# A change to a kernel

A Trainium2 kernel in Tile for eight cores. Each change is traced through the code before it is run; then its result is given, and at the end why.

## The inputs

From the reference program:

~~~python
D_MODEL = 1024
BATCH = 1
SEQ = 512
DEPTH = 1
HG_HEADS = 8
HG_DK = 128
HG_DV = 128
HG_WIDTH = HG_HEADS * HG_DK
HG_VWIDTH = HG_HEADS * HG_DV
HG_CHUNK = 64
NSA_HEADS = 16
NSA_KV = 4
NSA_GROUP = NSA_HEADS // NSA_KV
NSA_DH = 64
NSA_WIDTH = NSA_HEADS * NSA_DH
NSA_KVW = NSA_KV * NSA_DH
CMP_LEN = 32
CMP_STRIDE = 16
CMP_HIDDEN = 256
SEL_BLOCK = 64
SEL_TOPK = 16
WINDOW = 512
Q_BLOCK = 64
ROPE_THETA = 500000.0
ROPE_DIM = NSA_DH // 4
D_FF = 4 * D_MODEL
PLE_DIM = 256
EPS = 1e-6
NEG = -1e30
IN_SIZES = [HG_WIDTH, HG_WIDTH, HG_VWIDTH, HG_VWIDTH,
            NSA_WIDTH, 6 * NSA_KVW, 3 * NSA_HEADS,
            D_MODEL, D_MODEL]
N_IN = int(sum(IN_SIZES))
SPLIT_POINTS = [int(v) for v in np.cumsum(IN_SIZES)[:-1]]
kernel_name = "hybrid_hgrn2_nsa_sandwich_block"
_drawn_inputs = setup_float32
def setup_float32(seed: int = 0) -> dict:
    key = jax.random.key(0)
    k = jax.random.split(key, 24)
    f32 = jnp.float32
    nrm = lambda kk, shape, sc: jax.random.normal(kk, shape, f32) * sc
    gain = lambda kk, n: 1.0 + 0.05 * jax.random.normal(kk, (DEPTH, n), f32)
    return {
        "x": nrm(k[0], (BATCH, SEQ, D_MODEL), 1.0),
        "p": nrm(k[1], (DEPTH, BATCH, SEQ, PLE_DIM), 1.0),
        "w_in": nrm(k[2], (DEPTH, D_MODEL, N_IN), D_MODEL ** -0.5),
        "w_branch_a": nrm(k[3], (DEPTH, HG_VWIDTH, D_MODEL), HG_VWIDTH ** -0.5),
        "w_branch_b": nrm(k[4], (DEPTH, NSA_WIDTH, D_MODEL), NSA_WIDTH ** -0.5),
        "w_out": nrm(k[5], (DEPTH, D_MODEL, D_MODEL), D_MODEL ** -0.5),
        "norm_pre_mix": gain(k[6], D_MODEL),
        "norm_post_mix": gain(k[7], D_MODEL),
        "norm_pre_mlp": gain(k[8], D_MODEL),
        "norm_post_mlp": gain(k[9], D_MODEL),
        "hg_lb_logits": nrm(k[10], (DEPTH + 1, HG_WIDTH), 0.5),
        "hg_gnorm": gain(k[11], HG_DV),
        "cmp_pe_k": nrm(k[12], (DEPTH, CMP_LEN, NSA_DH), 0.1),
        "cmp_pe_v": nrm(k[13], (DEPTH, CMP_LEN, NSA_DH), 0.1),
        "cmp_wk1": nrm(k[14], (DEPTH, CMP_LEN * NSA_DH, CMP_HIDDEN), (CMP_LEN * NSA_DH) ** -0.5),
        "cmp_wk2": nrm(k[15], (DEPTH, CMP_HIDDEN, NSA_DH), CMP_HIDDEN ** -0.5),
        "cmp_wv1": nrm(k[16], (DEPTH, CMP_LEN * NSA_DH, CMP_HIDDEN), (CMP_LEN * NSA_DH) ** -0.5),
        "cmp_wv2": nrm(k[17], (DEPTH, CMP_HIDDEN, NSA_DH), CMP_HIDDEN ** -0.5),
        "w_up": nrm(k[18], (DEPTH, D_MODEL, D_FF), D_MODEL ** -0.5),
        "w_down": nrm(k[19], (DEPTH, D_FF, D_MODEL), D_FF ** -0.5),
        "w_ple": nrm(k[20], (DEPTH, PLE_DIM, D_MODEL), PLE_DIM ** -0.5),
        "w_ple_gate": nrm(k[21], (DEPTH, D_MODEL, D_MODEL), D_MODEL ** -0.5),
        "norm_ple": gain(k[22], D_MODEL),
    }
def setup_float32(seed=0):
    import zlib
    import numpy as np
    out = dict(_drawn_inputs(seed))
    spreads = {}
    factors = {'cmp_pe_k': 8.0}
    for name, (base, spread) in spreads.items():
        noise = np.random.default_rng([zlib.crc32(name.encode()), seed]).standard_normal(out[name].shape)
        drawn = base * np.exp(spread * noise) if base else spread * noise
        out[name] = jnp.asarray(drawn.astype(out[name].dtype))
    for name, factor in factors.items():
        out[name] = (out[name] * factor).astype(out[name].dtype)
    return out
def setup_inputs():
    return {k: jnp.asarray(v).astype(jnp.bfloat16) for k, v in setup_float32(0).items()}
~~~

## The kernel

This version passes the check below.

~~~python
import ml_dtypes
import numpy as np
from contextlib import ExitStack
import concourse.bass as bass
import concourse.tile as tile
from concourse import mybir
AF = mybir.ActivationFunctionType
OP = mybir.AluOpType
AX = mybir.AxisListType
BF = mybir.dt.bfloat16
F32 = mybir.dt.float32
I32 = mybir.dt.int32
U8 = mybir.dt.uint8
D = 1024
T = 512
TOK = 64
EPS = 1e-6
NEG = -1e30
CORES = ("core_a", "core_b", "hbm")
LEVELS = [256, 128, 64, 32, 16, 8, 4, 2, 1]
GROUPS = [list(range(8))]
KV = 454
def input_shard_spec():
    return {
        "x": (None, CORES, None),
        "p": (None, None, CORES, None),
        "w_in": (None, CORES, None),
        "hg_lb_logits": (None, CORES),
    }
def _tables():
    bf = ml_dtypes.bfloat16
    p = np.arange(128)
    ident = np.eye(128)
    sel = np.zeros((128, 2, 128))
    msk = np.zeros((128, 2, 128))
    for h in range(2):
        q = h * 64 + p % 64
        sel[p, h, q] = 1.0
        msk[:, h, :] = np.where(np.arange(128)[None, :] > q[:, None], NEG, 0.0)
    half = 8
    inv = (500000.0 ** (-np.arange(half) * 2.0 / 16)).astype(np.float32)
    ang = np.arange(T, dtype=np.float32)[None, :] * inv[:, None]
    cos, sin = np.cos(ang), np.sin(ang)
    c = np.ones((128, T))
    s = np.zeros((128, T))
    rot = np.zeros((128, 128))
    swap = np.zeros((128, 128))
    swap[p, (p + 64) % 128] = 1.0
    for b in range(2):
        for d in range(16):
            c[b * 64 + d] = cos[d % 8]
            s[b * 64 + d] = sin[d % 8]
        for d in range(8):
            rot[b * 64 + d + 8, b * 64 + d] = -1.0
            rot[b * 64 + d, b * 64 + d + 8] = 1.0
    cm = np.zeros((128, 4, 32))
    valid = np.zeros((128, 4))
    for i in range(4):
        tt = i * 128 + p
        cm[:, i, :] = np.where(16 * np.arange(32)[None, :] + 31 <= tt[:, None], 0.0, NEG)
        valid[:, i] = tt >= 31
    ones = np.full((128, 128), 1.0 / 1024)
    ss, tt = p[:, None], p[None, :]
    dec = []
    for L in LEVELS[2:]:
        same = (ss // (2 * L)) == (tt // (2 * L))
        sp, tp = ss % (2 * L), tt % (2 * L)
        dec.append(same & np.where(tp >= L, (sp >= L) & (sp <= tp), (sp > tp) & (sp < L)))
    dec += [ss <= tt, ss > tt, np.ones((128, 128))]
    main = np.concatenate([ident, ones], axis=1).astype(bf)
    rest = np.concatenate([sel.reshape(128, -1), msk.reshape(128, -1), rot, swap, cm.reshape(128, -1), valid]
                          + dec + [c, s], axis=1).astype(bf)
    masks = np.zeros((128, 7, 64), np.uint8)
    ss, tt = (p % 64)[:, None], np.arange(64)[None, :]
    for n, L in enumerate(LEVELS[3:]):
        same = (ss // (2 * L)) == (tt // (2 * L))
        masks[:, n, :] = same & ((ss // L) % 2 == 0) & ((tt // L) % 2 == 1)
    masks[:, 6, :] = ss == tt
    return main, rest, masks
def _weave(*gens):
    live = [list(g) for g in gens]
    first = live[0]
    while first in live:
        for g in list(live):
            for _ in range(g[1]):
                if next(g[0], "end") == "end":
                    live.remove(g)
                    break
def kernel(tc, ins, outs):
    nc = tc.nc
    out = outs[0]
    main_np, rest_np, mask_np = _tables()
    main_d = nc.inline_tensor(main_np, name="tbl_main")
    rest_d = nc.inline_tensor(rest_np, name="tbl_rest")
    mask_d = nc.inline_tensor(mask_np, name="tbl_mask")
    w_in = ins["w_in"][0]
    with ExitStack() as st:
        cst = st.enter_context(tc.tile_pool(name="cst", bufs=1))
        per = st.enter_context(tc.tile_pool(name="per", bufs=1))
        tmpl = st.enter_context(tc.tile_pool(name="tmpl", bufs=2))
        sml = st.enter_context(tc.tile_pool(name="sml", bufs=2))
        big = st.enter_context(tc.tile_pool(name="big", bufs=1))
        early = st.enter_context(ExitStack())
        wk = early.enter_context(tc.tile_pool(name="wk", bufs=1))
        tmp = early.enter_context(tc.tile_pool(name="tmp", bufs=2))
        sm = early.enter_context(tc.tile_pool(name="sm", bufs=2))
        stgs = early.enter_context(ExitStack())
        stg = stgs.enter_context(tc.tile_pool(name="stg", bufs=1, side="right"))
        sp_ = [sm]
        ps = st.enter_context(tc.tile_pool(name="ps", bufs=1, space=bass.MemoryType.PSUM))
        def psum(shape, dt=F32, tag="ps", bufs=6):
            return ps.tile(shape, dt, name=tag, tag=tag, bufs=bufs)
        sync = nc.sync
        x_own = wk.tile([64, D], BF, name="x_own")
        sync.dma_start(out=x_own[:], in_=ins["x"][0])
        st_a = stg.tile([128, 5, 8, 128], BF, name="st_a")
        st_f = st_a[:].rearrange("p j s f -> p (j s f)")
        main = cst.tile([128, 256], BF, name="main")
        nc.scalar.dma_start(out=main[:], in_=main_d[:, :])
        nr0 = cst.tile([8, 128], BF, name="nr0")
        sync.dma_start(out=nr0[:], in_=ins["norm_pre_mix"][0, :].rearrange("(k p) -> k p", p=128))
        sync.dma_start(out=st_f[:, 0:2048], in_=w_in[:, 0:2048])
        st_k = stg.tile([128, 1584], BF, name="st_k")
        sync.dma_start(out=st_k[:], in_=w_in[:, 5120:6704])
        nrm = cst.tile([34, 128], BF, name="nrm")
        st_g = stg.tile([128, 2, 8, 128], BF, name="st_g")
        rest = cst.tile([128, rest_np.shape[1]], BF, name="rest")
        masks = cst.tile([128, 7, 64], U8, name="masks")
        gw = cst.tile([128, 128], BF, name="gw")
        pe_t = wk.tile([32, 128], BF, name="pe_t")
        w1 = wk.tile([128, 32, 256], BF, name="w1")
        w2k = wk.tile([128, 2, 2, 64], BF, name="w2k")
        w2v = wk.tile([128, 2, 64], BF, name="w2v")
        p_own = wk.tile([64, 256], BF, name="p_own")
        w_ple = wk.tile([128, 2, D], BF, name="w_ple")
        def gated(dep, t_, src):
            flat, d = t_, dep
            while len(flat.shape) > 2:
                flat = flat[:, 0]
            while len(d.shape) > 2:
                d = d[:, 0]
            nc.vector.tensor_copy(flat[0:1, 0:1], d[0:1, 0:1])
            sync.dma_start(out=t_, in_=src)
        def bigload(dep, pool, src, bufs):
            t_ = pool.tile([128, 4096], BF, name="big", tag="big", bufs=bufs)
            v = t_[:].rearrange("p (a b) -> p a b", a=src.shape[1])
            if dep is None:
                sync.dma_start(out=v, in_=src)
            else:
                gated(dep, v, src)
            return v
        def rows(name, r):
            return ins[name][0].rearrange("(k p) n -> p k n", p=128)[:, r * 4:(r + 1) * 4, :]
        NB1 = 4
        ident, ones = main[:, 0:128], main[:, 128:256]
        o = [0]
        def take(n):
            a = rest[:, o[0]:o[0] + n]
            o[0] += n
            return a
        sel = take(256).rearrange("p (h q) -> p h q", h=2)
        msk = take(256).rearrange("p (h q) -> p h q", h=2)
        rot = take(128)
        swap = take(128)
        cmask = take(128).rearrange("p (i n) -> p i n", i=4)
        valid = take(4)
        dec = take(1280).rearrange("p (n t) -> p n t", t=128)
        rope = take(1024)
        def rsqrt(dst, x, n, np_=128):
            sm = sp_[0]
            def small(nm, dt=F32):
                return sm.tile([128, n], dt, name=f"rs_{nm}{n}")[0:np_]
            h, y, b = small("h"), small("y"), small("b", I32)
            nc.vector.tensor_scalar(h, x, -0.5, None, OP.mult)
            nc.vector.tensor_single_scalar(b, x.bitcast(I32), 1, OP.logical_shift_right)
            nc.vector.tensor_scalar(y.bitcast(I32), b, -1.0, float(0x5F3759DF), OP.mult, OP.add)
            for it in range(2):
                t1 = small("t")
                nc.vector.tensor_tensor(t1, y, y, OP.mult)
                nc.vector.tensor_tensor(t1, t1, h, OP.mult)
                d_ = dst if it == 1 else y
                nc.vector.scalar_tensor_tensor(d_, t1, 1.5, y, OP.add, OP.mult)
        ssq = sm.tile([64, 1], F32, name="ssq")
        junk = stg.tile([64, D], BF, name="junk")
        nc.scalar.activation(junk[:], x_own[:], AF.Square, accum_out=ssq[:])
        xv = sm.tile([64, 1], F32, name="xv")
        nc.vector.tensor_scalar(xv[:], ssq[:], 1.0 / D, EPS, OP.mult, OP.add)
        rs = sm.tile([64, 1], F32, name="rs0")
        rsqrt(rs[:], xv[:], 1, 64)
        xs = stg.tile([64, D], BF, name="xs")
        nc.vector.tensor_scalar(xs[:], x_own[:], rs[:], None, OP.mult)
        pn = psum([128, 8], BF)
        nc.tensor.transpose(pn[:], nr0[:], ident[0:8, 0:8])
        nw0 = cst.tile([128, 8], F32, name="nw0")
        nc.vector.tensor_copy(nw0[:], pn[:])
        pt = psum([128, 8, TOK], BF)
        for k in range(8):
            nc.tensor.transpose(pt[:, k, :], xs[:, k * 128:(k + 1) * 128], ident[0:64, 0:64])
        uo = stg.tile([128, 8, TOK], BF, name="uo")
        nc.vector.tensor_tensor(uo[:], pt[:], nw0[:].unsqueeze(2).to_broadcast([128, 8, TOK]), OP.mult)
        gated(uo[:], st_f[:, 2048:5120], w_in[:, 2048:5120])
        sync.dma_start(out=rest[:], in_=rest_d[:, :])
        sync.dma_start(out=masks[:], in_=mask_d[:, :, :])
        sync.dma_start(out=gw[:], in_=ins["hg_gnorm"][:].partition_broadcast(128))
        norm_names = ["norm_post_mix", "norm_pre_mlp", "norm_post_mlp", "norm_ple"]
        for n, nm in enumerate(norm_names):
            nc.scalar.dma_start(out=nrm[n * 8:(n + 1) * 8, :], in_=ins[nm][0, :].rearrange("(k p) -> k p", p=128))
        nc.scalar.dma_start(out=nrm[32:34, :], in_=ins["hg_lb_logits"][:, :])
        pn = psum([128, 34], BF)
        nc.tensor.transpose(pn[:], nrm[:], ident[0:34, 0:34])
        nw = cst.tile([128, 34], F32, name="nw")
        nc.vector.tensor_copy(nw[:], pn[:])
        st_v = stg.tile([128, 8, KV], BF, name="st_v")
        for h in range(2):
            dv = st_v[:].rearrange("p (g h) c -> p g h c", h=2)[:, :, h, :]
            sv = st_k[:, 0:1536].rearrange("p (t g d) -> p g t d", t=6, g=4)
            for at, ty, n in ((0, 0, 3), (192, 4, 1), (256, 2, 2), (384, 5, 1)):
                nc.vector.tensor_copy(dv[:, :, at:at + 64 * n].rearrange("p g (t d) -> p g t d", d=64), sv[:, :, ty:ty + n, :])
        nc.vector.tensor_copy(st_v[:, :, 448:454].rearrange("p s (t j) -> p s t j", j=2),
                              st_k[:, 1536:1584].rearrange("p (t s j) -> p s t j", t=3, j=2))
        wqf = wk.tile([128, 8, 2, 128], BF, name="wqf")
        wig = wk.tile([128, 8, 3, 128], BF, name="wig")
        wkv = wk.tile([128, 8, KV], BF, name="wkv")
        wgg = wk.tile([128, 8, 2, 128], BF, name="wgg")
        uT = wk.tile([128, 8, 8, TOK], BF, name="uT")
        with tc.collective(replica_groups=GROUPS, shared_outs=[wqf[:], wig[:], wkv[:], wgg[:], uT[:]], sems=5) as cc:
            s0, s1, s2, s3, s4 = cc.sems
            pj = "R p j S f -> S p R j f"
            i0 = cc.remote_dma_broadcast_einops(wqf[:], st_a[:, 0:2], remote_sem=s0, rearrange=pj)
            i4 = cc.remote_dma_broadcast_einops(uT[:], uo[:], remote_sem=s4, repeat="R p k f -> S p k R f")
            i2 = cc.remote_dma_broadcast_einops(wkv[:], st_v[:], remote_sem=s2, rearrange="R p S f -> S p R f")
            i1 = cc.remote_dma_broadcast_einops(wig[:], st_a[:, 2:5], remote_sem=s1, rearrange=pj)
            cc.wait_inc(s0, i0, acquire=[wqf[:]])
            cc.wait_inc(s4, i4, acquire=[uT[:]])
            cc.wait_inc(s2, i2, acquire=[wkv[:]])
            cc.wait_inc(s1, i1, acquire=[wig[:]])
            gated(st_a[:, 4], w1[0:64], ins["cmp_wk1"][0].rearrange("(l d) h -> d l h", d=64))
            sync.dma_start(out=w1[64:128], in_=ins["cmp_wv1"][0].rearrange("(l d) h -> d l h", d=64))
            sync.dma_start(out=pe_t[:, 0:64], in_=ins["cmp_pe_k"][0])
            sync.dma_start(out=pe_t[:, 64:128], in_=ins["cmp_pe_v"][0])
            for s_ in range(2):
                sync.dma_start(out=w2k[:, :, s_, :], in_=ins["cmp_wk2"][0].rearrange("(h p) d -> p h d", p=128))
            sync.dma_start(out=w2v[:], in_=ins["cmp_wv2"][0].rearrange("(h p) d -> p h d", p=128))
            sync.dma_start(out=p_own[:], in_=ins["p"][0, 0])
            sync.dma_start(out=st_g[:].rearrange("p j s f -> p (j s f)"), in_=w_in[:, 6704:8752])
            sync.dma_start(out=w_ple[:], in_=ins["w_ple"][0].rearrange("(k p) n -> p k n", p=128))
            i3 = cc.remote_dma_broadcast_einops(wgg[:], st_g[:], remote_sem=s3, rearrange=pj)
            cc.wait_inc(s3, i3, acquire=[wgg[:]])
        stgs.close()
        mid = st.enter_context(tc.tile_pool(name="mid", bufs=1, side="right", reuse_waits="tile"))
        lbd = sm.tile([128, 1], F32, name="lbd")
        nc.vector.tensor_tensor(lbd[:], nw[:, 32:33], nw[:, 33:34], OP.subtract)
        lbt = sm.tile([128, 1], F32, name="lbt")
        nc.scalar.activation(lbt[:], lbd[:], AF.Tanh, scale=0.5)
        lbA = cst.tile([128, 1], F32, name="lbA")
        lbB = cst.tile([128, 1], F32, name="lbB")
        lbN = cst.tile([128, 1], F32, name="lbN")
        nc.vector.tensor_scalar(lbA[:], lbt[:], 0.25, 0.75, OP.mult, OP.add)
        nc.vector.tensor_scalar(lbB[:], lbt[:], -0.25, 0.25, OP.mult, OP.add)
        nc.vector.tensor_scalar(lbN[:], lbB[:], -1.0, None, OP.mult)
        at_d = wk.tile([128, 4, 128], BF, name="at_d")
        nc.gpsimd.memset(at_d[:], 0.0)
        cd = wk.tile([128, 4, 64], BF, name="cd")
        nc.gpsimd.memset(cd[:], 0.0)
        kcT = wk.tile([128, T + 16], BF, name="kcT")
        nc.gpsimd.memset(kcT[:, T:], 0.0)
        vblk = wk.tile([64, 128], BF, name="vblk")
        nc.gpsimd.memset(vblk[:], 0.0)
        def proj(lhs):
            pp = psum([128, T])
            for k in range(8):
                nc.tensor.matmul(pp[:], lhs(k), uT[:, k].rearrange("p r f -> p (r f)"), start=(k == 0), stop=(k == 7))
            return pp
        pf = proj(lambda k: wqf[:, k, 1, :])
        thf = wk.tile([128, T], F32, name="thf")
        nc.scalar.activation(thf[:], pf[:], AF.Tanh, scale=0.5)
        pq = proj(lambda k: wqf[:, k, 0, :])
        thq = wk.tile([128, T], F32, name="thq")
        nc.scalar.activation(thq[:], pq[:], AF.Tanh, scale=0.5)
        lgf = wk.tile([128, T], F32, name="lgf")
        nc.scalar.activation(lgf[:], thf[:], AF.Ln, bias=lbA[:], scale=lbB[:])
        lhi = wk.tile([128, T], BF, name="lhi")
        nc.vector.tensor_copy(lhi[:], lgf[:])
        llo = wk.tile([128, T], BF, name="llo")
        nc.vector.tensor_tensor(llo[:], lgf[:], lhi[:], OP.subtract)
        kh = wk.tile([128, T], BF, name="kh")
        nc.vector.tensor_scalar(kh[:], thf[:], lbN[:], lbB[:], OP.mult, OP.add)
        qh = wk.tile([128, T], BF, name="qh")
        nc.vector.scalar_tensor_tensor(qh[:], thq[:], 1.0, pq[:], OP.add, OP.mult)
        def roped(pp, scale, nm):
            raw = wk.tile([128, T], BF, name=f"raw_{nm}")
            nc.scalar.activation(raw[:], pp[:], AF.Copy, scale=scale)
            pr = psum([128, T])
            nc.tensor.matmul(pr[:], rot, raw[:], start=True, stop=True)
            a = tmp.tile([128, T], BF, name="rp_a", bufs=1)
            nc.vector.tensor_tensor(a[:], raw[:], rope[:, 0:T], OP.mult)
            b = tmp.tile([128, T], BF, name="rp_b", bufs=1)
            nc.vector.tensor_tensor(b[:], pr[:], rope[:, T:2 * T], OP.mult)
            r = wk.tile([128, T], BF, name=f"rp_{nm}")
            nc.vector.tensor_tensor(r[:], a[:], b[:], OP.add)
            return raw, r
        _, kA = roped(proj(lambda k: wkv[:, k, 128:256]), 1.0, "k")
        lT = wk.tile([128, 2, 4, 128], BF, name="lT")
        for h, src in enumerate((lhi, llo)):
            ptl = psum([128, 4, 128], BF)
            for i in range(4):
                nc.tensor.transpose(ptl[:, i, :], src[:, i * 128:(i + 1) * 128], ident)
            nc.vector.tensor_copy(lT[:, h], ptl[:])
        pkc = proj(lambda k: wkv[:, k, 0:128])
        nc.scalar.activation(kcT[:, 0:T], pkc[:], AF.Copy)
        pkB = psum([128, T])
        nc.tensor.matmul(pkB[:], swap, kA[:], start=True, stop=True)
        kB = wk.tile([128, T], BF, name="kB")
        nc.scalar.activation(kB[:], pkB[:], AF.Copy)
        qraw, qr = roped(proj(lambda k: wig[:, k, 2, :]), 0.125, "q")
        v_i = wk.tile([128, 4, 128], BF, name="v_i")
        v_s = wk.tile([128, 4, 128], BF, name="v_s")
        gs = wk.tile([128, 4, 128], F32, name="gs")
        g6 = wk.tile([128, 4, 6], F32, name="g6")
        gwf = cst.tile([128, 128], F32, name="gwf")
        CQ = 0.5 * 128 ** -0.5
        nc.vector.tensor_scalar(gwf[:], gw[:], 0.5 * 0.5 * CQ, None, OP.mult)
        zg = per.tile([128, 8, 2, TOK], BF, name="zg")
        msg_g = per.tile([128, 8, 2, TOK], BF, name="msg_g")
        msg = per.tile([128, 8, 2, TOK], BF, name="msg")
        def gen_tok():
            for i in range(4):
                pt = psum([128, 390])
                lw = [uT[:, k, 2 * i:2 * i + 2, :].rearrange("p r f -> p (r f)") for k in range(8)]
                for k in range(8):
                    nc.tensor.matmul(pt[:, 0:256], lw[k], wig[:, k, 0:2, :].rearrange("p j f -> p (j f)"), start=(k == 0), stop=(k == 7))
                for k in range(8):
                    nc.tensor.matmul(pt[:, 256:390], lw[k], wkv[:, k, 320:454], start=(k == 0), stop=(k == 7))
                nc.vector.tensor_copy(v_i[:, i, :], pt[:, 0:128])
                nc.scalar.activation(v_s[:, i, :], pt[:, 256:384], AF.Copy)
                tg = tmp.tile([128, 128], F32, name="tg")
                nc.scalar.activation(tg[:], pt[:, 128:256], AF.Tanh, scale=0.5)
                nc.vector.scalar_tensor_tensor(gs[:, i, :], tg[:], 1.0, pt[:, 128:256], OP.add, OP.mult)
                t6 = sm.tile([128, 6], F32, name="t6")
                nc.scalar.activation(t6[:], pt[:, 384:390], AF.Tanh, scale=0.5)
                nc.vector.tensor_scalar(g6[:, i, :], t6[:], 0.25, 0.25, OP.mult, OP.add)
                yield
            nc.gpsimd.tensor_tensor(gs[:], gs[:], gwf[:].unsqueeze(1).to_broadcast([128, 4, 128]), OP.mult)
        def gen_gates():
            for j in range(2):
                pg = proj(lambda k: wgg[:, k, j, :])
                nc.scalar.activation(msg_g[:, :, j, :], pg[:].rearrange("p (s t) -> p s t", s=8), AF.Tanh, scale=0.5)
                yield
        def gen_hgrn():
            at_o = wk.tile([128, 6, 128], BF, name="at_o")
            def diag(zq, zk, n):
                pd = psum([128, 4, 64])
                for i in range(4):
                    for b in range(2):
                        c = slice(i * 128 + b * 64, i * 128 + b * 64 + 64)
                        nc.tensor.matmul(pd[b * 64:b * 64 + 64, i, :], zk[:, c], zq[:, c], start=True, stop=True)
                nc.vector.copy_predicated(cd[:], masks[:, n, :].unsqueeze(1).to_broadcast([128, 4, 64]), pd[:])
            def scores(L):
                n = LEVELS.index(L)
                pdd = psum([128, 4, 128])
                for i in range(4):
                    if L >= 128:
                        tabs = [(i, 7 if (i * 128 // L) % 2 else 8)]
                        if L == 256 and i in (0, 3):
                            tabs.append((1 if i == 0 else 2, 9))
                    else:
                        tabs = [(i, n - 2)]
                    ops = [(a, w, h) for a, w in tabs for h in range(2)]
                    for m, (a, w, h) in enumerate(ops):
                        nc.tensor.matmul(pdd[:, i, :], lT[:, h, a, :], dec[:, w, :], start=(m == 0), stop=(m == len(ops) - 1))
                e = tmp.tile([128, T], BF, name="lv_e")
                nc.scalar.activation(e[:], pdd[:].rearrange("p a b -> p (a b)"), AF.Exp)
                z = tmp.tile([128, T], BF, name="lv_z")
                v4 = lambda a: a.rearrange("p (n h l) -> p n h l", h=2, l=L)
                ev, zv, qv, kv = v4(e[:]), v4(z[:]), v4(qh[:]), v4(kh[:])
                nc.vector.tensor_tensor(zv[:, :, 1, :], ev[:, :, 1, :], qv[:, :, 1, :], OP.mult)
                nc.vector.tensor_tensor(zv[:, :, 0, :], ev[:, :, 0, :], kv[:, :, 0, :], OP.mult)
                return z
            def apply(L, z):
                n = LEVELS.index(L)
                if L == 256:
                    po = psum([128, 2, 256])
                    for s_ in range(2):
                        nc.tensor.matmul(po[:, s_, :], z[:, s_ * 128:(s_ + 1) * 128], z[:, 256:512], start=True, stop=True)
                    nc.vector.tensor_copy(at_o[:, 0:4, :].rearrange("p a b -> p (a b)"), po[:].rearrange("p a b -> p (a b)"))
                elif L == 128:
                    po = psum([128, 2, 128])
                    for s_ in range(2):
                        nc.tensor.matmul(po[:, s_, :], z[:, s_ * 256:s_ * 256 + 128], z[:, s_ * 256 + 128:s_ * 256 + 256], start=True, stop=True)
                    nc.vector.tensor_copy(at_o[:, 4:6, :], po[:])
                elif L == 64:
                    po = psum([64, 4, 64])
                    for i in range(4):
                        nc.tensor.matmul(po[:, i, :], z[:, i * 128:i * 128 + 64], z[:, i * 128 + 64:i * 128 + 128], start=True, stop=True)
                    nc.vector.tensor_copy(at_d[0:64, :, 64:128], po[:])
                else:
                    diag(z, z, n - 3)
            diag(qh, kh, 6)
            prev = None
            for L in LEVELS:
                z = scores(L)
                yield
                if prev:
                    apply(*prev)
                    yield
                prev = (L, z)
            apply(*prev)
            for b in range(2):
                nc.vector.tensor_copy(at_d[b * 64:b * 64 + 64, :, b * 64:b * 64 + 64], cd[b * 64:b * 64 + 64])
            yield
            off = {(0, 2): 0, (0, 3): 1, (1, 2): 2, (1, 3): 3, (0, 1): 4, (2, 3): 5}
            po = psum([128, 4, 128], tag="acc", bufs=2)
            for i in range(4):
                for s_ in range(i + 1):
                    a = at_d[:, i, :] if s_ == i else at_o[:, off[(s_, i)], :]
                    nc.tensor.matmul(po[:, i, :], a, v_i[:, s_, :], start=(s_ == 0), stop=(s_ == i))
            yield
            ss4 = sm.tile([128, 4], F32, name="ss4")
            for i in range(4):
                junk2 = tmp.tile([128, 128], BF, name="junk2")
                nc.scalar.activation(junk2[:], po[:, i, :], AF.Square, accum_out=ss4[:, i:i + 1])
            yield
            xv4 = sm.tile([128, 4], F32, name="xv4")
            nc.vector.tensor_scalar(xv4[:], ss4[:], CQ * CQ / 128, EPS, OP.mult, OP.add)
            rs4 = sm.tile([128, 4], F32, name="rs4")
            rsqrt(rs4[:], xv4[:], 4)
            ya = wk.tile([128, 4, 128], BF, name="ya")
            for i in range(4):
                nc.vector.scalar_tensor_tensor(ya[:, i, :], po[:, i, :], rs4[:, i:i + 1], gs[:, i, :], OP.mult, OP.mult)
            yield
            pt = psum([128, T], BF)
            for i in range(4):
                nc.tensor.transpose(pt[:, i * 128:(i + 1) * 128], ya[:, i, :], ident)
            nc.vector.tensor_copy(msg[:, :, 0, :], pt[:].rearrange("p (s t) -> p s t", s=8))
        pcT = wk.tile([64, 4, 128], BF, name="pcT")
        def gen_cmp():
            pp = psum([128, 32], BF)
            nc.tensor.transpose(pp[:], pe_t[:], ident[0:32, 0:32])
            peT = wk.tile([128, 32], BF, name="peT")
            nc.vector.tensor_copy(peT[:], pp[:])
            blk = wk.tile([128, 32, 32], BF, name="blk")
            kc2 = kcT[:].rearrange("p (n l) -> p l n", l=16)
            for r in range(2):
                nc.gpsimd.tensor_tensor(blk[:, 16 * r:16 * r + 16, :], kc2[:, :, r:32 + r],
                                        peT[:, 16 * r:16 * r + 16].unsqueeze(2).to_broadcast([128, 16, 32]), OP.add)
            yield
            hx = wk.tile([128, 4, 32], F32, name="hx")
            for hh in range(2):
                ph = [psum([128, 32]) for _ in range(2)]
                for l in range(32):
                    for kv in range(2):
                        nc.tensor.matmul(ph[kv][:], w1[kv * 64:(kv + 1) * 64, l, hh * 128:(hh + 1) * 128],
                                         blk[kv * 64:(kv + 1) * 64, l, :], start=(l == 0), stop=(l == 31), skip_group_check=True)
                for kv in range(2):
                    nc.vector.tensor_copy(hx[:, kv * 2 + hh, :], ph[kv][:])
                yield
            hx2 = wk.tile([128, 4, 32], F32, name="hx2")
            nc.vector.tensor_tensor(hx2[:], hx[:], hx[:], OP.mult)
            nc.vector.tensor_scalar(hx2[:], hx2[:], 0.044715, 1.0, OP.mult, OP.add)
            nc.vector.tensor_tensor(hx2[:], hx2[:], hx[:], OP.mult)
            hth = wk.tile([128, 4, 32], F32, name="hth")
            nc.scalar.activation(hth[:], hx2[:], AF.Tanh, scale=0.7978845608028654)
            nc.vector.tensor_scalar(hx[:], hx[:], 0.5, None, OP.mult)
            yield
            hgk = wk.tile([128, 2, 32], BF, name="hgk")
            nc.vector.scalar_tensor_tensor(hgk[:], hth[:, 0:2], 1.0, hx[:, 0:2], OP.add, OP.mult)
            hgv = wk.tile([128, 2, 2, 32], BF, name="hgv")
            for s_ in range(2):
                nc.vector.scalar_tensor_tensor(hgv[:, :, s_, :], hth[:, 2:4], 1.0, hx[:, 2:4], OP.add, OP.mult)
            pk = psum([128, 32])
            for hh in range(2):
                nc.tensor.matmul(pk[:], w2k[:, hh].rearrange("p a b -> p (a b)"), hgk[:, hh, :],
                                 start=(hh == 0), stop=(hh == 1))
            kcmp = wk.tile([128, 32], BF, name="kcmp")
            nc.vector.tensor_copy(kcmp[:], pk[:])
            pv = psum([64, 64])
            for hh in range(2):
                nc.tensor.matmul(pv[:], hgv[:, hh].rearrange("p a b -> p (a b)"), w2v[:, hh, :],
                                 start=(hh == 0), stop=(hh == 1))
            nc.vector.tensor_copy(vblk[0:32, 0:64], pv[0:32, :])
            nc.vector.tensor_copy(vblk[32:64, 64:128], pv[32:64, :])
            yield
            psc = [psum([128, 4, 32]) for _ in range(2)]
            for i in range(4):
                for j in range(2):
                    nc.tensor.matmul(psc[j][:, i, :], qraw[64 * j:64 * j + 64, i * 128:(i + 1) * 128], kcmp[64 * j:64 * j + 64, :],
                                     start=True, stop=True)
            sc = wk.tile([128, 4, 2, 32], F32, name="sc")
            for j in range(2):
                nc.vector.tensor_tensor(sc[:, :, j, :], psc[j][:], cmask, OP.add)
            mx = sm.tile([128, 8], F32, name="mx8")
            sc8 = sc[:].rearrange("p i j n -> p (i j) n")
            nc.vector.tensor_reduce(mx[:], sc8, AX.X, OP.max)
            nc.vector.tensor_tensor(sc8, sc8, mx[:].unsqueeze(2).to_broadcast([128, 8, 32]), OP.subtract)
            nc.scalar.activation(sc8, sc8, AF.Exp)
            yield
            rsum = sm.tile([128, 8], F32, name="rsum8")
            nc.vector.tensor_reduce(rsum[:], sc8, AX.X, OP.add)
            cf = sm.tile([128, 8], F32, name="cf8")
            nc.vector.reciprocal(cf[:], rsum[:])
            cf42 = cf[:].rearrange("p (i j) -> p i j", j=2)
            nc.vector.tensor_tensor(cf42, cf42, g6[:, :, 0:2], OP.mult)
            nc.vector.tensor_tensor(cf42, cf42, valid.unsqueeze(2).to_broadcast([128, 4, 2]), OP.mult)
            pcm = wk.tile([128, 4, 64], BF, name="pcm")
            nc.vector.tensor_tensor(pcm[:].rearrange("p i (j n) -> p (i j) n", j=2), sc8,
                                    cf[:].unsqueeze(2).to_broadcast([128, 8, 32]), OP.mult)
            ppc = psum([64, 4, 128], BF)
            for i in range(4):
                nc.tensor.transpose(ppc[:, i, :], pcm[:, i, :], ident)
            nc.vector.tensor_copy(pcT[:], ppc[:])
        def gen_att():
            def soft(i, ty):
                nk = (i + 1) * 128
                pbs, rsm = [], sm.tile([128, 2], F32, name="rsm", bufs=3)
                for j in range(2):
                    hs = slice(64 * j, 64 * j + 64)
                    kr = kA if j == ty else kB
                    pS = psum([128, T])
                    nc.tensor.matmul(pS[:, 0:nk], qr[hs, i * 128:(i + 1) * 128], kr[hs, 0:nk], start=True, stop=False)
                    for h in range(2):
                        nc.tensor.matmul(pS[:, i * 128:nk], sel[hs, h, :], msk[hs, h, :], start=False, stop=(h == 1))
                    nm = sm.tile([128, 1], F32, name="nm", bufs=4)
                    nc.vector.tensor_reduce(nm[:], pS[:, 0:nk], AX.X, OP.max, negate=True)
                    pb = tmp.tile([128, T], BF, name="pb", bufs=6)
                    nc.scalar.activation(pb[:, 0:nk], pS[:, 0:nk], AF.Exp, bias=nm[:], accum_out=rsm[:, j:j + 1])
                    pbs.append(pb)
                return i, ty, pbs, rsm
            def trans(i, ty, pbs, rsm):
                nk = (i + 1) * 128
                coef = sm.tile([128, 2], F32, name="coef", bufs=3)
                nc.vector.reciprocal(coef[:], rsm[:])
                nc.vector.tensor_tensor(coef[:], coef[:], g6[:, i, 2 + 2 * ty:4 + 2 * ty], OP.mult)
                pT = psum([128, 8, 128], BF)
                for j in range(2):
                    nc.vector.tensor_scalar(pbs[j][:, 0:nk], pbs[j][:, 0:nk], coef[:, j:j + 1], None, OP.mult)
                    for kt in range(i + 1):
                        nc.tensor.transpose(pT[:, j * (i + 1) + kt, :], pbs[j][:, kt * 128:(kt + 1) * 128], ident)
                pTs = tmp.tile([128, 8, 128], BF, name="pTs")
                n2 = 2 * (i + 1)
                if ty == 0:
                    nc.vector.tensor_copy(pTs[:, 0:n2, :], pT[:, 0:n2, :])
                else:
                    nc.scalar.activation(pTs[:, 0:n2, :], pT[:, 0:n2, :], AF.Copy)
                return i, ty, pTs
            ybs = {}
            def av(i, ty, pTs):
                if ty == 0:
                    ybs[i] = psum([128, 128], tag="acc", bufs=2)
                yb = ybs[i]
                for j in range(2):
                    for kt in range(i + 1):
                        nc.tensor.matmul(yb[64 * j:64 * j + 64, :], v_s[:, kt, ty * 64:(ty + 1) * 64], pTs[:, j * (i + 1) + kt, :],
                                         start=(ty == 0 and kt == 0), stop=False, skip_group_check=True)
                if ty == 1:
                    nc.tensor.matmul(yb[:], vblk[:], pcT[:, i, :], start=False, stop=True, skip_group_check=True)
                    nc.scalar.activation(msg[:, 2 * i:2 * i + 2, 1, :], yb[:].rearrange("p (s t) -> p s t", s=2), AF.Copy)
            units = [(i, ty) for i in (0, 1, 2, 3) for ty in range(2)]
            a, b = [], []
            for u in units + [None, None]:
                if u:
                    a.append(soft(*u))
                    yield
                if len(a) > (1 if u else 0):
                    b.append(trans(*a.pop(0)))
                    yield
                if len(b) > (1 if u else 0):
                    av(*b.pop(0))
                    yield
            while b:
                av(*b.pop(0))
                yield
        def gen_own():
            pxo = psum([128, 8, TOK], BF)
            for k in range(8):
                nc.tensor.transpose(pxo[:, k, :], x_own[:, k * 128:(k + 1) * 128], ident[0:64, 0:64])
            nc.vector.tensor_copy(hT[:], pxo[:])
            yield
            ppo = psum([128, 2, TOK], BF)
            for k in range(2):
                nc.tensor.transpose(ppo[:, k, :], p_own[:, k * 128:(k + 1) * 128], ident[0:64, 0:64])
            pT_own = wk.tile([128, 2, TOK], BF, name="pT_own")
            nc.vector.tensor_copy(pT_own[:], ppo[:])
            yield
            ppw = psum([128, 8, TOK])
            for n in range(8):
                for k in range(2):
                    nc.tensor.matmul(ppw[:, n, :], w_ple[:, k, n * 128:(n + 1) * 128], pT_own[:, k, :], start=(k == 0), stop=(k == 1))
            nc.scalar.activation(pw[:], ppw[:], AF.Copy)
        hT = per.tile([128, 8, TOK], F32, name="hT")
        pw = per.tile([128, 8, TOK], F32, name="pw")
        hg = gen_hgrn()
        wa, wb, wo = [], [], []
        def gen_load():
            for r in range(2):
                wa.append(bigload(w_ple[:] if r == 0 else None, big, rows("w_branch_a", r), NB1))
                yield
            for r in range(2):
                wb.append(bigload(None, big, rows("w_branch_b", r), NB1))
                yield
            for r in range(2):
                wo.append(bigload(None, mid, rows("w_out", r), 3))
                yield
        ld = gen_load()
        for _ in ld:
            pass
        _weave((gen_tok(), 1), (hg, 1))
        _weave((gen_cmp(), 1), (hg, 1))
        _weave((gen_own(), 1), (hg, 1))
        _weave((gen_gates(), 1), (hg, 1))
        zy = per.tile([128, 8, 2, TOK], BF, name="zy")
        with tc.collective(replica_groups=GROUPS, shared_outs=[zg[:]], sems=1) as cc:
            (r_,) = cc.sems
            inc = cc.remote_dma_broadcast_einops(zg[:], msg_g[:], remote_sem=r_, rearrange="R p S j f -> S p R j f")
            cc.wait_inc(r_, inc, acquire=[zg[:]])
        _weave((gen_att(), 1), (hg, 1))
        for _ in hg:
            pass
        with tc.collective(replica_groups=GROUPS, shared_outs=[zy[:]], sems=1) as cc:
            (r_,) = cc.sems
            inc = cc.remote_dma_broadcast_einops(zy[:], msg[:], remote_sem=r_, rearrange="R p S j f -> S p R j f")
            cc.wait_inc(r_, inc, acquire=[zy[:]])
        early.close()
        sp_[0] = sml
        late = st.enter_context(tc.tile_pool(name="late", bufs=1, reuse_waits="tile"))
        big2 = st.enter_context(tc.tile_pool(name="big2", bufs=1, reuse_waits="tile"))
        wup_src = ins["w_up"][0].rearrange("(k p) n -> p k n", p=128)
        NB2 = 12
        wup = [bigload(None, big2, wup_src[:, :, c * 512:(c + 1) * 512], NB2) for c in range(8)]
        wdn = [bigload(None, big2, rows("w_down", r), NB2) for r in range(8)]
        wpg = [bigload(None, big, rows("w_ple_gate", r), NB1) for r in range(2)]
        def gemm_half(w, rhs, half):
            pp_ = psum([128, 4, TOK])
            for n in range(4):
                c = (half * 4 + n) * 128
                for k in range(8):
                    nc.tensor.matmul(pp_[:, n, :], w[k // 4][:, k % 4, c:c + 128], rhs(k), start=(k == 0), stop=(k == 7))
            return pp_
        def nwb(n, half):
            return nw[:, n * 8 - 8 + half * 4:n * 8 - 8 + half * 4 + 4].unsqueeze(2).to_broadcast([128, 4, TOK])
        def halves(t_, half):
            return t_[:, half * 4:half * 4 + 4, :]
        def meansq(sqs):
            pm = psum([128, TOK])
            for k in range(8):
                nc.tensor.matmul(pm[:], ones, sqs[k // 4][:, k % 4, :], start=(k == 0), stop=(k == 7))
            return pm
        def bcast(a):
            return a.unsqueeze(1).to_broadcast([128, 4, TOK])
        mg = late.tile([128, 8, TOK], BF, name="mg")
        for half in range(2):
            pa = gemm_half(wa, lambda k: zy[:, k, 0, :], half)
            pb_ = gemm_half(wb, lambda k: zy[:, k, 1, :], half)
            m1 = tmpl.tile([128, 4, TOK], BF, name="m1")
            m2 = tmpl.tile([128, 4, TOK], BF, name="m2")
            nc.vector.scalar_tensor_tensor(m1[:], zg[:, half * 4:half * 4 + 4, 0, :], 1.0, pa[:], OP.add, OP.mult)
            nc.vector.scalar_tensor_tensor(m2[:], zg[:, half * 4:half * 4 + 4, 1, :], 1.0, pb_[:], OP.add, OP.mult)
            nc.vector.tensor_tensor(halves(mg, half), m1[:], m2[:], OP.add)
        def post_norm(pos, wn, pre=None):
            sqs, vals = [], []
            for half in range(2):
                sq = tmpl.tile([128, 4, TOK], BF, name="sq")
                nc.scalar.activation(sq[:], pos[half], AF.Square)
                sqs.append(sq)
                pv_ = tmpl.tile([128, 4, TOK], F32, name="pvw")
                nc.vector.tensor_tensor(pv_[:], pos[half], nwb(wn, half), OP.mult)
                vals.append(pv_)
            return vals, meansq(sqs)
        pos = [gemm_half(wo, lambda k: mg[:, k, :], half)[:] for half in range(2)]
        vals, pm = post_norm(pos, 1)
        xv = sml.tile([128, TOK], F32, name="xvt")
        nc.vector.tensor_scalar(xv[:], pm[:], EPS, None, OP.add)
        rs = sml.tile([128, TOK], F32, name="rst")
        rsqrt(rs[:], xv[:], TOK)
        hw = late.tile([128, 8, TOK], BF, name="hw")
        sqs = []
        for half in range(2):
            nc.vector.tensor_tensor(vals[half][:], vals[half][:], bcast(rs[:]), OP.mult)
            nc.vector.tensor_tensor(halves(hT, half), halves(hT, half), vals[half][:], OP.add)
            nc.vector.tensor_tensor(halves(hw, half), halves(hT, half), nwb(2, half), OP.mult)
            sq = tmpl.tile([128, 4, TOK], BF, name="sq")
            nc.scalar.activation(sq[:], halves(hT, half), AF.Square)
            sqs.append(sq)
        pm = meansq(sqs)
        r2 = late.tile([128, TOK], F32, name="r2")
        xv = sml.tile([128, TOK], F32, name="xvt")
        nc.vector.tensor_scalar(xv[:], pm[:], EPS, None, OP.add)
        nc.vector.reciprocal(r2[:], xv[:])
        r4 = late.tile([128, TOK], F32, name="r4")
        nc.vector.tensor_tensor(r4[:], r2[:], r2[:], OP.mult)
        ff = late.tile([128, 32, TOK], BF, name="ff")
        for c in range(8):
            pu = psum([128, 4, TOK])
            for n in range(4):
                for k in range(8):
                    nc.tensor.matmul(pu[:, n, :], wup[c][:, k, n * 128:(n + 1) * 128], hw[:, k, :], start=(k == 0), stop=(k == 7))
            ru = tmpl.tile([128, 4, TOK], BF, name="ru")
            nc.scalar.activation(ru[:], pu[:], AF.Relu)
            nc.vector.tensor_tensor(ff[:, c * 4:(c + 1) * 4, :], ru[:], ru[:], OP.mult)
        pd = psum([128, 8, TOK], tag="acc", bufs=2)
        for k in range(32):
            for n in range(8):
                nc.tensor.matmul(pd[:, n, :], wdn[k // 4][:, k % 4, n * 128:(n + 1) * 128], ff[:, k, :],
                                 start=(k == 0 and n == 0), stop=(k == 31), skip_group_check=True)
        pos = [pd[:, 0:4, :], pd[:, 4:8, :]]
        vals, pm = post_norm(pos, 3)
        xv = sml.tile([128, TOK], F32, name="xvt")
        nc.vector.tensor_tensor(xv[:], pm[:], r4[:], OP.mult)
        nc.vector.tensor_scalar(xv[:], xv[:], EPS, None, OP.add)
        rs = sml.tile([128, TOK], F32, name="rst")
        rsqrt(rs[:], xv[:], TOK)
        nc.vector.tensor_tensor(rs[:], rs[:], r2[:], OP.mult)
        hb = late.tile([128, 8, TOK], BF, name="hb")
        for half in range(2):
            nc.vector.tensor_tensor(vals[half][:], vals[half][:], bcast(rs[:]), OP.mult)
            nc.vector.tensor_tensor(halves(hT, half), halves(hT, half), vals[half][:], OP.add)
            nc.vector.tensor_copy(halves(hb, half), halves(hT, half))
        sqs, es = [], []
        for half in range(2):
            pg = gemm_half(wpg, lambda k: hb[:, k, :], half)
            th = tmpl.tile([128, 4, TOK], F32, name="thp")
            nc.scalar.activation(th[:], pg[:], AF.Tanh, scale=0.5)
            e = tmpl.tile([128, 4, TOK], F32, name="e_ple")
            nc.vector.scalar_tensor_tensor(e[:], th[:], 1.0, halves(pw, half), OP.add, OP.mult)
            sq = tmpl.tile([128, 4, TOK], BF, name="sq")
            nc.scalar.activation(sq[:], e[:], AF.Square)
            sqs.append(sq)
            nc.vector.tensor_tensor(e[:], e[:], nwb(4, half), OP.mult)
            es.append(e)
        pm = meansq(sqs)
        xv = sml.tile([128, TOK], F32, name="xvt")
        nc.vector.tensor_scalar(xv[:], pm[:], 0.25, EPS, OP.mult, OP.add)
        rs = sml.tile([128, TOK], F32, name="rst")
        rsqrt(rs[:], xv[:], TOK)
        nc.vector.tensor_scalar(rs[:], rs[:], 0.5, None, OP.mult)
        fin = late.tile([128, 8, TOK], BF, name="fin")
        pfo = psum([128, 4, 128], BF)
        osb = late.tile([128, 512], BF, name="osb")
        for half in range(2):
            nc.vector.tensor_tensor(es[half][:], es[half][:], bcast(rs[:]), OP.mult)
            nc.vector.tensor_tensor(halves(fin, half), halves(hT, half), es[half][:], OP.add)
            for k in range(4):
                nc.tensor.transpose(pfo[half * 64:half * 64 + 64, k, :], fin[:, half * 4 + k, :], ident)
        nc.vector.tensor_copy(osb[:], pfo[:].rearrange("p a b -> p (a b)"))
        every = late.tile([128, 8, 512], BF, name="every")
        with tc.collective(replica_groups=GROUPS, shared_outs=[every[:]], sems=1) as cc:
            (r_,) = cc.sems
            inc = cc.remote_dma_broadcast_einops(every[:], osb[:], remote_sem=r_, repeat="R p f -> S p R f")
            cc.wait_inc(r_, inc, acquire=[every[:]])
        ov = out[0].rearrange("(r t) (h d) -> h t r d", t=64, h=2)
        for h in range(2):
            sync.dma_start(out=ov[h], in_=every[h * 64:h * 64 + 64])
~~~

## The check

Each version is built for the chip and then run in the instruction-level simulator with its race detector on. The run must end, and the outputs must be finite and agree with the reference within bounds. A version can fail by a data race, a semaphore race, a deadlock, NaN or inf, wrong values, a read of memory that it has not written, or a refusal by the build. The simulator fills memory that was never written with NaN and refuses most reads of bytes that still belong to an earlier tile. Tile gives a tile its slot at its first write; tiles of one tag take their slots in the order in which the code first writes them, while other ready work may be reordered; a deadlock over slots is found when the kernel is built.

## Change 1, to the kernel above

~~~diff
--- before.py
+++ after.py
@@ -199,13 +199,14 @@
         uo = stg.tile([128, 8, TOK], BF, name="uo")
         nc.vector.tensor_tensor(uo[:], pt[:], nw0[:].unsqueeze(2).to_broadcast([128, 8, TOK]), OP.mult)
         gated(uo[:], st_f[:, 2048:5120], w_in[:, 2048:5120])
-        sync.dma_start(out=rest[:], in_=rest_d[:, :])
-        sync.dma_start(out=masks[:], in_=mask_d[:, :, :])
-        sync.dma_start(out=gw[:], in_=ins["hg_gnorm"][:].partition_broadcast(128))
+        gated(uo[:], rest[:], rest_d[:, :])
+        gated(uo[:], masks[:], mask_d[:, :, :])
+        gated(uo[:], gw[:], ins["hg_gnorm"][:].partition_broadcast(128))
+        nc.vector.tensor_copy(nrm[:, 0:1], uo[0:34, 0, 0:1])
         norm_names = ["norm_post_mix", "norm_pre_mlp", "norm_post_mlp", "norm_ple"]
         for n, nm in enumerate(norm_names):
-            nc.scalar.dma_start(out=nrm[n * 8:(n + 1) * 8, :], in_=ins[nm][0, :].rearrange("(k p) -> k p", p=128))
-        nc.scalar.dma_start(out=nrm[32:34, :], in_=ins["hg_lb_logits"][:, :])
+            sync.dma_start(out=nrm[n * 8:(n + 1) * 8, :], in_=ins[nm][0, :].rearrange("(k p) -> k p", p=128))
+        sync.dma_start(out=nrm[32:34, :], in_=ins["hg_lb_logits"][:, :])
         pn = psum([128, 34], BF)
         nc.tensor.transpose(pn[:], nrm[:], ident[0:34, 0:34])
         nw = cst.tile([128, 34], F32, name="nw")
@@ -235,15 +236,15 @@
             cc.wait_inc(s2, i2, acquire=[wkv[:]])
             cc.wait_inc(s1, i1, acquire=[wig[:]])
             gated(st_a[:, 4], w1[0:64], ins["cmp_wk1"][0].rearrange("(l d) h -> d l h", d=64))
-            sync.dma_start(out=w1[64:128], in_=ins["cmp_wv1"][0].rearrange("(l d) h -> d l h", d=64))
-            sync.dma_start(out=pe_t[:, 0:64], in_=ins["cmp_pe_k"][0])
-            sync.dma_start(out=pe_t[:, 64:128], in_=ins["cmp_pe_v"][0])
+            gated(st_a[:, 4], w1[64:128], ins["cmp_wv1"][0].rearrange("(l d) h -> d l h", d=64))
+            gated(st_a[:, 4], pe_t[:, 0:64], ins["cmp_pe_k"][0])
+            gated(st_a[:, 4], pe_t[:, 64:128], ins["cmp_pe_v"][0])
             for s_ in range(2):
-                sync.dma_start(out=w2k[:, :, s_, :], in_=ins["cmp_wk2"][0].rearrange("(h p) d -> p h d", p=128))
-            sync.dma_start(out=w2v[:], in_=ins["cmp_wv2"][0].rearrange("(h p) d -> p h d", p=128))
-            sync.dma_start(out=p_own[:], in_=ins["p"][0, 0])
-            sync.dma_start(out=st_g[:].rearrange("p j s f -> p (j s f)"), in_=w_in[:, 6704:8752])
-            sync.dma_start(out=w_ple[:], in_=ins["w_ple"][0].rearrange("(k p) n -> p k n", p=128))
+                gated(st_a[:, 4], w2k[:, :, s_, :], ins["cmp_wk2"][0].rearrange("(h p) d -> p h d", p=128))
+            gated(st_a[:, 4], w2v[:], ins["cmp_wv2"][0].rearrange("(h p) d -> p h d", p=128))
+            gated(st_a[:, 4], p_own[:], ins["p"][0, 0])
+            gated(st_a[:, 4], st_g[:].rearrange("p j s f -> p (j s f)"), w_in[:, 6704:8752])
+            gated(st_a[:, 4], w_ple[:], ins["w_ple"][0].rearrange("(k p) n -> p k n", p=128))
             i3 = cc.remote_dma_broadcast_einops(wgg[:], st_g[:], remote_sem=s3, rearrange=pj)
             cc.wait_inc(s3, i3, acquire=[wgg[:]])
         stgs.close()
@@ -592,13 +593,13 @@
         wa, wb, wo = [], [], []
         def gen_load():
             for r in range(2):
-                wa.append(bigload(w_ple[:] if r == 0 else None, big, rows("w_branch_a", r), NB1))
+                wa.append(bigload(w_ple[:], big, rows("w_branch_a", r), NB1))
                 yield
             for r in range(2):
-                wb.append(bigload(None, big, rows("w_branch_b", r), NB1))
+                wb.append(bigload(w_ple[:], big, rows("w_branch_b", r), NB1))
                 yield
             for r in range(2):
-                wo.append(bigload(None, mid, rows("w_out", r), 3))
+                wo.append(bigload(w_ple[:], mid, rows("w_out", r), 3))
                 yield
         ld = gen_load()
         for _ in ld:
@@ -627,7 +628,7 @@
         NB2 = 12
         wup = [bigload(None, big2, wup_src[:, :, c * 512:(c + 1) * 512], NB2) for c in range(8)]
         wdn = [bigload(None, big2, rows("w_down", r), NB2) for r in range(8)]
-        wpg = [bigload(None, big, rows("w_ple_gate", r), NB1) for r in range(2)]
+        wpg = [bigload(w_ple[:], big, rows("w_ple_gate", r), NB1) for r in range(2)]
         def gemm_half(w, rhs, half):
             pp_ = psum([128, 4, TOK])
             for n in range(4):
~~~

### Trace

1. The diff, hunk by hunk.
   - Hunk 1a: `rest`, `masks` and `gw` go through `gated(uo[:], ...)`, so a one-element VectorE copy precedes each load.
   - Hunk 1b: `nc.vector.tensor_copy(nrm[:, 0:1], uo[0:34, 0, 0:1])` is new, and the five `nrm` loads move from `nc.scalar` to `sync`.
   - Hunk 2: eight loads inside the first collective (`w1[64:128]`, both `pe_t` halves, `w2k`, `w2v`, `p_own`, `st_g`, `w_ple`) are gated on `st_a[:, 4]`.
   - Hunk 3: all six loads of `gen_load` name `w_ple[:]` as `dep`; before, only the first did. Tags: "big" in pools `big` and `mid`.
   - Hunk 4: both `wpg` loads, late in the code, name `w_ple[:]` as `dep`.
   - No PSUM bank, semaphore count or shape changes.

2. Hunk 1a. `gated` strips dims until two remain, then runs `nc.vector.tensor_copy(flat[0:1, 0:1], d[0:1, 0:1])` and `sync.dma_start(out=t_, in_=src)`. For `masks`, [128, 7, 64] becomes [128, 64], and one bf16 value is cast to one U8 byte. `uo` is written by the preceding `tensor_tensor`. Can the junk element survive? The load covers the whole tile, and a write after a write to one tile is ordered by Tile's tracking. The cast is SBUF to SBUF with one input, and the byte is replaced whatever its value. Closed.

3. Hunk 1b. `nrm` is [34, 128]; the copy takes partitions 0..33, column 0, from `uo[0:34, 0, 0:1]`, also 34 by 1. Loads n = 0, 1, 3 cover rows 0..7, 8..15, 24..31, and the last covers 32..33, so all 34 rows by 128 columns are rewritten before `nc.tensor.transpose(pn[:], nrm[:], ident[0:34, 0:34])`. HWDGE serves both SP and ACT by the Trainium skill's DMA page, so the queue change is legal. Each load writes after the copy and the transpose reads after each load, all tracked. Closed.

4. Hunk 2. `st_a[:, 4]` is [128, 8, 128], so `d` is [128, 128] and the element is flat column 4096, which `gated(uo[:], st_f[:, 2048:5120], ...)` loaded. Does reading it beside the sends `i0` and `i1` conflict? The sends read `st_a` too, and these reads of the same SBUF tile do not conflict. For `w1[64:128]` the destination starts at partition 64 and the source at partition 0; a copy with a single SBUF input is not the two-input case that the skill warns of. `w2k[:, :, s_, :]` writes (0, 0, s_, 0) for s_ = 0 and 1, distinct bytes. `pe_t[:, 64:128]` touches column 64 only. Each is covered by its own load.

5. Hunk 2, `st_g`: the flattened view is 2-D, its column 0 is stamped and the load of 2048 columns follows; `i3` reads `st_g` afterwards. No wait was removed, since the loads remain. Closed.

6. Hunk 3. `w_ple[:]` gives `d` as [128, 1024], loaded in hunk 2. For r = 0 and 1 of `wa`, then `wb`, four tiles take the four "big" slots (NB1 = 4); `wo` takes two of three slots in `mid`. Can a VectorE copy into a `mid` slot stall the kernel? `mid` reuses the right side after `stgs.close()`, so the copy may wait until the staging tiles are released, including `st_g` after `i3`. All VectorE work that feeds `st_g` precedes these copies in the code, and no increment of the first collective depends on them. Every core runs the same code. It costs time, with no cycle. At this place `early` is open and `w_ple` is live. Closed.

7. Hunk 4, owner of the bytes. `w_ple = wk.tile([128, 2, D], BF, name="w_ple")`, and `wk = early.enter_context(...)`. After the exchange of `zy` stands `early.close()`. Only then come `late`, `big2`, and the changed `wpg = [bigload(w_ple[:], big, rows("w_ple_gate", r), NB1) for r in range(2)]`. So `gated` reads `w_ple` after its pool has closed. The old line passed `None` and read nothing there. Of the tiles read below `early.close()`, the others (`hT`, `pw`, `zg`, `zy`, `nw`, `main`, `wa`, `wb`, `wo`) lie in `per`, `cst`, `big` or `mid`; none lies in `early`.

8. Who takes the space? `late` and `big2` open right after the close. `big2` alone is 12 slots of 8192 bytes, 96 KiB per partition, and `late` opens ahead of it. `wk` holds `uT` at 8 KiB, `w1` at 16 KiB, and `wqf`, `wig`, `wkv` and `wgg` at roughly 21 KiB together before most of its smaller tiles, so `w_ple`, 4 KiB near these, falls in the region that `late` and the sixteen `wup`/`wdn` loads reuse. All sixteen are written in code order before the first `wpg` copy, and the first `wup` loads need nothing beyond the released space.

9. Does slot waiting hold the read early? The `wpg` copy writes slots 0 and 1 of "big", held by `wa[0]` and `wa[1]` until the `pa` matmuls of both halves finish. The read therefore comes after the merge matmuls, long after `early` has ended.

10. Could the release of `w_ple` be held for this reader? If the release counted accessors traced after the close, `wup` would wait for the `wpg` copy, which waits on `wa`, read by `gemm_half(wa, ...)` with `zy` only. That path has no cycle: `pa` and `pb_` of two halves need four of six "ps" slots, and `m1` and `m2` have two slots each. So a pass is conceivable. The printed lines do not show how a read of a closed pool's tile is treated.

11. If the read is not held, it meets bytes of `late` or `big2`. The value itself is harmless, because the `wpg` load overwrites it, so wrong outputs do not follow; the read itself is what the simulator or the builder refuses.

12. Weighing. Hunks 1 to 3 only add ordering and close. The one fault is the read of `w_ple` below `early.close()`, met on every schedule. A refused read of memory owned by other tiles is the likeliest form, with a refusal at build time next, and a pass only if the release waits for the late reader.

Verdict before the run: it reads memory that it has not written, or goes out of bounds (chance of passing: 27 in 100).

### Result

The version passed the check.

## Why change 1 passed

A near version was refused by the build:

~~~text
AssertionError: TensorCopy output 0 (nrm_134) accesses 1 partitions starting at partition 8; an SBUF/PSUM operand of a non-DMA instruction must start at partition 0 (up to 128 partitions), 64 (up to 64) or 32 or 96 (up to 32)
~~~

From that version to this one:

~~~diff
--- before.py
+++ after.py
@@ -203,8 +203,9 @@
         gated(uo[:], masks[:], mask_d[:, :, :])
         gated(uo[:], gw[:], ins["hg_gnorm"][:].partition_broadcast(128))
+        nc.vector.tensor_copy(nrm[:, 0:1], uo[0:34, 0, 0:1])
         norm_names = ["norm_post_mix", "norm_pre_mlp", "norm_post_mlp", "norm_ple"]
         for n, nm in enumerate(norm_names):
-            gated(uo[:], nrm[n * 8:(n + 1) * 8, :], ins[nm][0, :].rearrange("(k p) -> k p", p=128))
-        gated(uo[:], nrm[32:34, :], ins["hg_lb_logits"][:, :])
+            sync.dma_start(out=nrm[n * 8:(n + 1) * 8, :], in_=ins[nm][0, :].rearrange("(k p) -> k p", p=128))
+        sync.dma_start(out=nrm[32:34, :], in_=ins["hg_lb_logits"][:, :])
         pn = psum([128, 34], BF)
         nc.tensor.transpose(pn[:], nrm[:], ident[0:34, 0:34])
~~~

The place where this change could most easily break the build is the ordering stamp on `nrm`. The near version used `gated(uo[:], nrm[n * 8:(n + 1) * 8, :], ...)`, whose VectorE copy writes `flat[0:1, 0:1]`. For n = 1 that is one partition starting at 8, and the build refused exactly that output. The rule comes from the message: such an operand must start at partition 0, 64, 32 or 96, with the stated limits.

`nc.vector.tensor_copy(nrm[:, 0:1], uo[0:34, 0, 0:1])` keeps the rule: both operands start at 0 and span 34 partitions. The five loads then start at rows 0, 8, 16, 24 and 32, but they are DMAs, which the message exempts, and they rewrite every stamped byte. The stamp into `w1[64:128]` starts at 64, also allowed.

The other risk is `bigload(w_ple[:], big, rows("w_ple_gate", r), NB1)` after `early.close()`. It passed. Likely the release of `w_ple` counts every accessor, this late copy included, so tiles over its space wait. No cycle follows: the copy needs the `wa` slots, freed by `gemm_half(wa, ...)`; `pa` and `pb_` for both halves take four of six "ps" slots. The near run was refused at `nrm`, so its message says nothing about this read.

On a chip. No chip run of this version is shown, and a pass in the simulator leaves that open.

The trace in hindsight. Step 12 and the verdict failed. Step 7 is right that the read stands below the close, and step 11 speaks only of a read that is not held; step 9 ("long after `early` has ended") and step 12 took that place in the code's order to mean the bytes had changed owner. Release was assumed to happen at `early.close()`, although a tile's release depends on all of its accessors and `late` and `big2` open with `reuse_waits="tile"`. Step 10 raised that possibility and found no cycle, but step 12 still ranked the read as a fault "met on every schedule".

Step 8 is right that all sixteen `wup`/`wdn` loads stand before the first `wpg` copy in code order, but that is not the order of the run. `NB2 = 12`, so the last four wait for slots that the up-projection matmuls must free, and `wpg` is in another pool.

Step 3 lists n = 0, 1, 3 and drops n = 2, rows 16..23. It also closed without testing the new copy's start partition, the rule the near version broke; step 4 checked only the two-input hazard for `w1[64:128]`. Step 1 counts eight loads in hunk 2, but the `w2k` line runs twice, so there are nine.

To carry over. When an ordering stamp is added with a compute copy, check the start partition of the slice it writes. When a stamp reads a tile after its pool closes, check whether the tile's release waits for that reader and whether that wait closes a cycle, before calling it a stale read.
